# A change to a kernel

A Trainium2 kernel in raw Bass for eight cores. Each change is traced through the code before it is run; then its result is given, and at the end why.

## The inputs

From the reference program:

~~~python
D_MODEL = 1024
BATCH = 1
SEQ = 512
DEPTH = 1
HEAD_DIM = 64
MIX_WIDTH = D_MODEL
FOX_WIDTH = MIX_WIDTH // 2
NSA_WIDTH = MIX_WIDTH - FOX_WIDTH
FOX_HEADS = FOX_WIDTH // HEAD_DIM
NSA_HEADS = NSA_WIDTH // HEAD_DIM
NSA_KV_HEADS = 2
NSA_GROUP = NSA_HEADS // NSA_KV_HEADS
NSA_KV_WIDTH = NSA_KV_HEADS * HEAD_DIM
Q_BLOCK = 128
CMP_BLOCK = 32
CMP_STRIDE = 16
CMP_HIDDEN = 2 * HEAD_DIM
SLC_BLOCK = 64
N_SELECT = 16
WINDOW = 512
ROPE_THETA = 10000.0
RMS_EPS = 1e-6
SLC_RATIO = SLC_BLOCK // CMP_STRIDE
CMP_PAD_LEFT = CMP_BLOCK // CMP_STRIDE - 1
N_OVERLAP = (SLC_BLOCK + CMP_BLOCK) // CMP_STRIDE - 1
IN_SPLITS = (FOX_WIDTH, FOX_WIDTH, FOX_WIDTH, FOX_HEADS, FOX_WIDTH,
             NSA_WIDTH, NSA_KV_WIDTH, NSA_KV_WIDTH, NSA_KV_WIDTH, NSA_KV_WIDTH,
             NSA_KV_WIDTH, NSA_KV_WIDTH, 3 * NSA_HEADS, NSA_WIDTH)
IN_WIDTH = 4 * FOX_WIDTH + FOX_HEADS + 2 * NSA_WIDTH + 6 * NSA_KV_WIDTH + 3 * NSA_HEADS
kernel_name = 'hybrid_fox_nsa_block'
def setup_inputs(seed: int = 0) -> dict:
    key = jax.random.key(seed)
    ks = jax.random.split(key, 16)
    f32 = jnp.float32
    def nrm(k, shape, fan_in):
        return jax.random.normal(k, shape, f32) * (fan_in ** -0.5)
    flat = CMP_BLOCK * HEAD_DIM
    return {
        'x': jax.random.normal(ks[0], (BATCH, SEQ, D_MODEL), f32),
        'c': jax.random.normal(ks[1], (BATCH, D_MODEL), f32),
        'g_pre': 1.0 + 0.05 * jax.random.normal(ks[2], (DEPTH, D_MODEL), f32),
        'g_post': 1.0 + 0.05 * jax.random.normal(ks[3], (DEPTH, D_MODEL), f32),
        'w_ada': nrm(ks[4], (DEPTH, D_MODEL, 3 * D_MODEL), D_MODEL),
        'b_ada': 0.01 * jax.random.normal(ks[5], (DEPTH, 3 * D_MODEL), f32),
        'w_in': nrm(ks[6], (DEPTH, D_MODEL, IN_WIDTH), D_MODEL),
        'b_forget': jax.random.uniform(ks[7], (DEPTH, FOX_HEADS), f32, 3.0, 6.0),
        'w_cmp_k1': nrm(ks[8], (DEPTH, flat, CMP_HIDDEN), flat),
        'w_cmp_k2': nrm(ks[9], (DEPTH, CMP_HIDDEN, HEAD_DIM), CMP_HIDDEN),
        'w_cmp_v1': nrm(ks[10], (DEPTH, flat, CMP_HIDDEN), flat),
        'w_cmp_v2': nrm(ks[11], (DEPTH, CMP_HIDDEN, HEAD_DIM), CMP_HIDDEN),
        'pe_cmp_k': 0.1 * jax.random.normal(ks[12], (DEPTH, CMP_BLOCK, HEAD_DIM), f32),
        'pe_cmp_v': 0.1 * jax.random.normal(ks[13], (DEPTH, CMP_BLOCK, HEAD_DIM), f32),
        'w_out': nrm(ks[14], (DEPTH, MIX_WIDTH, D_MODEL), MIX_WIDTH),
    }
def setup_inputs(seed=0):
    import zlib
    import numpy as np
    out = dict(_drawn_inputs(seed))
    spreads = {}
    factors = {'b_ada': 4.216, 'pe_cmp_k': 8.0, 'pe_cmp_v': 3.267}
    for name, (base, spread) in spreads.items():
        noise = np.random.default_rng([zlib.crc32(name.encode()), seed]).standard_normal(out[name].shape)
        drawn = base * np.exp(spread * noise) if base else spread * noise
        out[name] = jnp.asarray(drawn.astype(out[name].dtype))
    for name, factor in factors.items():
        out[name] = (out[name] * factor).astype(out[name].dtype)
    return out
~~~

## The kernel

This version passes the check below. Parts that the changes do not touch are left out, as marked.

~~~python
from contextlib import ExitStack
import concourse.bass as bass
from concourse import mybir
F32 = mybir.dt.float32
R32 = mybir.dt.float32r
ALU = mybir.AluOpType
ACT = mybir.ActivationFunctionType
AX_X = mybir.AxisListType.X
NCORES = 8
P = 128
SEQ = 512
DM = 1024
HD = 64
OWN = SEQ // NCORES
NT = SEQ // P
KD = DM // P
FOX_W = DM // 2
FOX_H = FOX_W // HD
NSA_H = FOX_H
NPAIR = FOX_H // 2
KV_W = 2 * HD
CMP_BLOCK, CMP_STRIDE = 32, 16
NCMP = (SEQ - CMP_BLOCK) // CMP_STRIDE + 1
NC = NCMP + 1
KC = CMP_BLOCK * HD // P
XW = SEQ + OWN
EPS = 1e-6
NEG = -1.0e30
QSCALE = HD ** -0.5
C_FQ, C_FK, C_FV, C_FF = 0, FOX_W, 2 * FOX_W, 3 * FOX_W
C_FZ = C_FF + FOX_H
C_NQ = C_FZ + FOX_W
C_KC = C_NQ + FOX_W
C_VC, C_KS, C_VS, C_KW, C_VW = (C_KC + i * KV_W for i in range(1, 6))
C_NG = C_KC + 6 * KV_W
C_NZ = C_NG + 3 * NSA_H
V_C, V_GPRE, V_BSHIFT, V_BSCALE, V_PEK, V_PEV, V_END = 0, 8, 16, 24, 32, 64, 96
K_ID, K_PAIR, K_CMASK, K_END = 0, P, 2 * P, 2 * P + NC
T_KC, T_KS, T_KW, T_VC, T_FK0, T_FK1 = range(6)
W6 = 6 * P
VN_W = 2 * KV_W + FOX_H
W2ND = 2 * P + VN_W
UNITS = []
# ... lines 44 to 49 left out
UNIT = {u: n for n, u in enumerate(UNITS)}
WIDTH = dict(ada=1024, w6=W6, wq=1024, w2nd=W2ND, w1k=1024, w1v=1024, fv=FOX_W, gate=1024, wz=1024, wo=1024)
NRAW = 11
SPLIT = [u for u in UNITS if u[0] in ("w6", "w2nd", "fv")]
SPLITN = {u: n for n, u in enumerate(SPLIT)}
NSPLIT = 4
XPARTS = ((0, 2), (2, 4), (4, 6), (6, 7), (7, 8))
XPIECE = (0, 0, 1, 1, 2, 2, 3, 4)
INST = [(2 * j + g, b) for j in range(2) for b in range(2) for g in range(2)] + [(j, None) for j in range(NPAIR)]
NI = len(INST)
N_NSA = 2 * NPAIR
def landed(u):
    return 16 * (UNIT[u] // NRAW + 1)
def core_program(nc, d):
    with ExitStack() as ctx:
        def sb(name, shape, dt=F32, scope=None):
            return (scope or ctx).enter_context(nc.sbuf_tensor(name, shape, dt))
        def sem(name):
            return ctx.enter_context(nc.semaphore(name))
        bank = [ctx.enter_context(nc.psum_tensor(f"bank{i}", [P, 512], F32)) for i in range(8)]
        ADA_BANK, MISC_BANK, RSTD_BANK, AWAKE_BANK = bank[6], bank[7], bank[5], bank[4]
        OWN_SUM, OWN_RSTD = MISC_BANK[0:OWN, 2 * P:2 * P + 1], MISC_BANK[:, 2 * P + OWN:2 * P + 2 * OWN]
        Q_BANK, NG_BANK, Z_BANK = bank[6], bank[7], bank[2]
        S_BANK, PT_BANK, ON_BANK, C_BANK = bank[4:6], bank[6], bank[7], bank[3]
        OF_BANK, YT_BANK, G_BANK, OUT_BANK = (bank[0], bank[3]), bank[1], bank[7], (bank[2], bank[4])
        ZT_BANK = bank[0][:, 256:512]
# ... lines 76 to 113 left out
        pc = sb("pc", [P, NPAIR, NC])
        pcs = sb("pcs", [P, 3, NPAIR])
        pcT = sb("pcT", [P, P])
        negm = sb("negm", [P, 2])
        rowsum = sb("rowsum", [P, NI])
        rinv = sb("rinv", [P, NI])
        ssq = sb("ssq", [P, 3])
        rstd_o = sb("rstd_o", [P, 1])
        mhalf = sb("mhalf", [P, NT + 1])
        rows = sb("rows", [P, 2, 512])
        xres = sb("xres", [P, 512])
        yT = sb("yT", [P, NPAIR, P])
        sz = sb("sz", [P, 512])
        with ExitStack() as early:
            xT = sb("xT", [P, KD, SEQ], F32, early)
            rstd = sb("rstd", [P, SEQ], F32, early)
            own_sq = sb("own_sq", [P, OWN], F32, early)
            ada_sb = sb("ada_sb", [P, 2 * P], F32, early)
            ada_col = sb("ada_col", [P, 2], F32, early)
            var = sb("var", [P, NT + 1], F32, early)
            rstd_col = sb("rstd_col", [P, NT + 1], F32, early)
            ident32 = sb("ident32", [P, 32], F32, early)
            with ExitStack() as stats:
                sq_even = sb("sq_even", [P, 2, SEQ], F32, stats)
                sq_odd = sb("sq_odd", [P, 2, SEQ], F32, stats)
            x_own = sb("x_own", [P, KD, OWN], F32, early)
            h32 = sb("h32", [P, SEQ], F32, early)
        with ExitStack() as mid:
            t_swap = sb("t_swap", [P, 3, SEQ], F32, mid)
            k32 = sb("k32", [P, 3, SEQ], F32, mid)
            B = sb("B", [P, 2, KC, 2, NCMP], F32, mid)
            qa = sb("qa", [P, NPAIR, HD], F32, mid)
            qb = sb("qb", [P, NPAIR, HD], F32, mid)
        with ExitStack() as late:
            prob = sb("prob", [P, 2, SEQ], F32, late)
            pT = sb("pT", [P, 2, SEQ], F32, late)
            vf = sb("vf", [P, NT, FOX_W], F32, late)
            y = sb("y", [P, 2 * NPAIR, HD], F32, late)
            gg = sb("gg", [P, 512], F32, late)
            gacc = sb("gacc", [P, 1024], F32, late)
            o_sb = sb("o_sb", [P, 512], F32, late)
            fz = sb("ff_z", [FOX_H, SEQ], F32, late)
            fe = sb("ff_e", [FOX_H, SEQ], F32, late)
        ctx.enter_context(nc.sbuf_tensor("region", [P, 7680], F32))
        with ExitStack() as ffs:
            mask_raw = sb("mask_raw", [P, SEQ], F32, ffs)
            selm_raw = sb("selm_raw", [P, NPAIR + 1, P], F32, ffs)
        fc = sb("ff_c", [FOX_H, SEQ])
        cum_hi0 = sb("cum_hi0", [FOX_H, SEQ], R32)
        raw_landed = [sem(f"raw_landed{i}") for i in range(NRAW)]
        cols_in, kon_in, cs_in, small_in, mask_in, rows_in, xres_in, ng_in, xo_in = (sem(n) for n in (
            "cols_in", "kon_in", "cs_in", "small_in", "mask_in", "rows_in", "xres_in", "ng_in", "xo_in"))
        x_in = [sem(f"x_in{i}") for i in range(len(XPARTS))]
        fills_done, consts_done = sem("fills_done"), sem("consts_done")
        even_done, odd_done, sq_summed, ident_in, osq_own = (sem(n) for n in (
            "even_done", "odd_done", "sq_summed", "ident_in", "osq_own"))
        var_ready, var_done, root_done, rstd_ready, rstd_done = (sem(n) for n in (
            "var_ready", "var_done", "root_done", "rstd_ready", "rstd_done"))
        tanhc_done, silc_done = sem("tanhc_done"), sem("silc_done")
        ada_ready, ada_copied, col_ready, mod_done, xn_done = (sem(n) for n in (
            "ada_ready", "ada_copied", "col_ready", "mod_done", "xn_done"))
        h_hi_done, own_done, h32_done, h_cut = (sem(n) for n in ("h_hi_done", "own_done", "h32_done", "h_cut"))
        hi_done, split_done, split_used = sem("hi_done"), sem("split_done"), sem("split_used")
        acc_ready, acc_copied, fk_lo_done = sem("acc_ready"), sem("acc_copied"), sem("fk_lo_done")
        fk_ready, fk_hi_done = sem("fk_ready"), sem("fk_hi_done")
        swapped, cos_done = sem("swapped"), sem("cos_done")
        sin_done, k32_done, nk_hi_done, nk_done = (sem(n) for n in ("sin_done", "k32_done", "nk_hi_done", "nk_done"))
        q_used, ng_ready, ng_tanh, gates_done = (sem(n) for n in ("q_used", "ng_ready", "ng_tanh", "gates_done"))
        qfox_done, qnsa_done, qT_ready, q_hi_done, q_cut = (sem(n) for n in (
            "qfox_done", "qnsa_done", "qT_ready", "q_hi_done", "q_cut"))
        kw_sin_done, bv_done, bk_done = sem("kw_sin_done"), sem("bv_done"), sem("bk_done")
        hid_mid, hid_rows, hid_copied, hid_ready, hid_tanh, hid_done, hid4_done = (sem(n) for n in (
            "hid_mid", "hid_rows", "hid_copied", "hid_ready", "hid_tanh", "hid_done", "hid4_done"))
        kc2_ready, kcb_hi_done, kcb_done, vc2_ready, vcz_done = (sem(n) for n in (
            "kc2_ready", "kcb_hi_done", "kcb_done", "vc2_ready", "vcz_done"))
        vn_ready, vn_act, vn_dve, fv_ready, fv_act, fv_dve = (sem(n) for n in (
            "vn_ready", "vn_act", "vn_dve", "fv_ready", "fv_act", "fv_dve"))
        ffT_ready, ff_abs, ff_e, ff_ln, ff_cum, ff_hi, ff_hi0, ff_lo = (sem(n) for n in (
            "ffT_ready", "ff_abs", "ff_e", "ff_ln", "ff_cum", "ff_hi", "ff_hi0", "ff_lo"))
        sc_ready, c_masked, c_shift, c_exp, c_prob, pcT_ready, pcT_copied = (sem(n) for n in (
            "sc_ready", "c_masked", "c_shift", "c_exp", "c_prob", "pcT_ready", "pcT_copied"))
        s_ready, max_done, exp_done, pt_ready, pt_copied, pv_done = (sem(n) for n in (
            "s_ready", "max_done", "exp_done", "pt_ready", "pt_copied", "pv_done"))
        cmp_ready, y_mixed = sem("cmp_ready"), sem("y_mixed")
        gate_acc, g_ready, gg_done = sem("gate_acc"), sem("g_ready"), sem("gg_done")
        z_used, z_tanh, sz_done, zT_ready, yn_done = (sem(n) for n in ("z_used", "z_tanh", "sz_done", "zT_ready", "yn_done"))
        y_done, yT_ready, yT_done, o_ready = (sem(n) for n in ("y_done", "yT_ready", "yT_done", "o_ready"))
        osq_done, osum_ready, ovar_done, orstd_done, omul_done, o_done, stored = (sem(n) for n in (
            "osq_done", "osum_ready", "ovar_done", "orstd_done", "omul_done", "o_done", "stored"))
        dve_own = sem("dve_own")
        ident = kon[:, K_ID:K_ID + P]
        released = {}
        for _k in range(KD):
            released["ada", 2 * _k], released["ada", 2 * _k + 1] = (ada_ready, _k + 1), (ada_ready, _k + 1)
            released["wq", _k] = (q_used, _k + 1)
            released["gate", _k] = (gate_acc, _k + 1)
            released["wz", _k] = (z_used, _k + 1)
        for _w, kind in enumerate(("w1k", "w1v")):
            released[kind, 0] = (hid_mid, _w + 1)
            released[kind, 1] = (hid_rows, _w + 1)
        for u in SPLIT:
            released[u] = (split_done, SPLITN[u] + 1)
        def wait_split_slot(eng, n):
            if n >= NSPLIT:
                eng.wait_ge(split_used, n - NSPLIT + 1)
        def block_inputs(eng, which, done):
            pe0 = (V_PEK, V_PEV)[which]
            for g in range(2):
                rows_g = slice(HD * g, HD * g + HD)
                for par in range(2):
                    if which == 0:
                        src = bass.AP(tensor=k32, offset=HD * g * 3 * SEQ + T_KC * SEQ + par,
                                      ap=[[3 * SEQ, HD], [2, KC], [CMP_STRIDE, NCMP]])
                    else:
                        src = bass.AP(tensor=bank[T_VC], offset=HD * g * 512 + par,
                                      ap=[[512, HD], [2, KC], [CMP_STRIDE, NCMP]])
                    pe = vecT[rows_g, pe0 + KC * par:pe0 + KC * par + KC].unsqueeze(2).to_broadcast([HD, KC, NCMP])
# ... lines 231 to 235 left out
        def _(sp):
            for i, (k0, k1) in enumerate(XPARTS):
                sp.dma_start(xT[:, k0:k1, :], d["xT"][:, k0:k1, 0:SEQ]).then_inc(x_in[i], 16)
            for n, u in enumerate(UNITS):
                if n >= NRAW:
# ... lines 241 to 244 left out
                if u == ("w6", 5):
                    sp.wait_ge(var_done, NT)
                    sp.dma_start(x_own[:, :, :], d["xT"][:, :, SEQ:XW]).then_inc(xo_in, 16)
                if u == ("w6", 7):
                    sp.dma_start(kon[:, P:K_END], d["consts"][:, P:K_END]).then_inc(kon_in, 16)
# ... lines 250 to 259 left out
                    sp.dma_start(selm_raw[:, :, :], d["selm"]).then_inc(mask_in, 16)
                if u == ("gate", 7):
                    sp.dma_start(rows[:, :, :], d["rows"]).then_inc(rows_in, 16)
                    sp.dma_start(xres[:, :], d["x_own"]).then_inc(xres_in, 16)
            sp.wait_ge(o_done, 1)
            sp.dma_start(d["out"], o_sb[:, :]).then_inc(stored, 16)
            sp.wait_ge(stored, 16)
        @block.gpsimd
        def _(pool):
            pool.memset(ones[:, :], 1.0).then_inc(fills_done, 1)
            pool.memset(mhalf[:, :], -0.5).then_inc(fills_done, 1)
            pool.memset(q_bd[:, :, :], 0.0).then_inc(fills_done, 1)
            pool.memset(vcz[:, :, :], 0.0).then_inc(fills_done, 1)
            pool.memset(hid[:, :, :], 0.0).then_inc(fills_done, 1)
            pool.memset(hsum[:, :], 0.0).then_inc(fills_done, 1)
            pool.wait_ge(fills_done, 2)
            for m in (0, 2):
                pool.wait_ge(var_done, m + 2)
                pool.tensor_tensor(rstd_col[:, m:m + 2], var[:, m:m + 2], mhalf[:, m:m + 2], ALU.pow).then_inc(root_done, 1)
            def low(n):
                u = SPLIT[n]
                w = WIDTH[u[0]]
                pool.wait_ge(hi_done, n + 1)
                s = n % NSPLIT
                pool.tensor_tensor(w_lo[:, s, 0:w], raw[:, UNIT[u] % NRAW, 0:w], w_hi[:, s, 0:w].bitcast(F32),
                                   ALU.subtract).then_inc(split_done, 1)
            def sine(i):
                pool.wait_ge(cs_in, 32)
                pool.wait_ge(swapped, 4 * i + 4)
                pool.tensor_tensor(t_swap[:, i, :], t_swap[:, i, :], cs[:, 1, :], ALU.mult).then_inc(sin_done, 1)
            for n in range(7):
                low(n)
            pool.wait_ge(var_done, NT + 1)
            pool.tensor_tensor(rstd_col[0:OWN, NT:NT + 1], var[0:OWN, NT:NT + 1], mhalf[0:OWN, NT:NT + 1], ALU.pow)\
                .then_inc(root_done, 1)
            low(7)
            sine(T_KC)
            sine(T_KS)
            for n in range(KD, KD + 4):
                low(n)
            pool.wait_ge(k32_done, 1)
            pool.wait_ge(sin_done, 2)
            block_inputs(pool, 0, bk_done)
            for n in range(KD + 4, len(SPLIT)):
                low(n)
            pool.wait_ge(ovar_done, 1)
            pool.tensor_tensor(rstd_o[:, :], ssq[:, 2:3], mhalf[:, 0:1], ALU.pow).then_inc(orstd_done, 1)
        @block.scalar
        def _(act):
            act.dma_start(vecT[:, :], d["vec_cols"]).then_inc(cols_in, 16)
            act.dma_start(ident, d["consts"][:, 0:P]).then_inc(ident_in, 16)
            act.wait_ge(cols_in, 16)
            act.activation(silc[:, 1, :], vecT[:, V_C:V_C + KD], ACT.Tanh, scale=0.5).then_inc(tanhc_done, 1)
            for j in range(KD // 2):
                act.wait_ge(x_in[XPIECE[2 * j]], 16)
                if j >= 2:
                    act.wait_ge(sq_summed, 2 * j - 3)
                act.activation(sq_even[:, j % 2, :], xT[:, 2 * j, :], ACT.Square).then_inc(even_done, 1)
            def high(n):
                u = SPLIT[n]
                w = WIDTH[u[0]]
                act.wait_ge(raw_landed[UNIT[u] % NRAW], landed(u))
                wait_split_slot(act, n)
                act.activation(w_hi[:, n % NSPLIT, 0:w], raw[:, UNIT[u] % NRAW, 0:w], ACT.Copy).then_inc(hi_done, 1)
            for c in range(KD):
                high(c)
                act.wait_ge(xn_done, c + 1)
                act.wait_ge(mod_done, 2 * c + 2)
                n = SEQ // 2 if c == 0 else SEQ
                act.activation(h_hi[:, c, 0:n], xT[:, c, 0:n], ACT.Identity, bias=shift[:, c:c + 1], scale=amul[:, c:c + 1])\
                   .then_inc(h_hi_done, 1)
                if c == 0:
                    act.activation(rstd[:, :], RSTD_BANK[:, :], ACT.Copy).then_inc(rstd_done, 1)
                if c == 5:
                    act.wait_ge(xo_in, 16)
                    act.activation(sq_odd[:, 0, :].rearrange("p (k t) -> p k t", k=KD), x_own[:, :, :], ACT.Square)\
                       .then_inc(osq_own, 1)
            act.wait_ge(own_done, 1)
            def swap_quarters(i):
                act.wait_ge(acc_ready, i + 1)
                for q in range(4):
                    act.activation(t_swap[32 * q:32 * q + 32, i, :], bank[i][32 * (q ^ 1):32 * (q ^ 1) + 32, :], ACT.Copy)\
                       .then_inc(swapped, 1)
            swap_quarters(T_KC)
            for j in range(2):
                if j == 0:
                    act.wait_ge(acc_ready, T_FK0 + 1)
                else:
                    act.wait_ge(split_used, KD)
                act.activation(fk_hi[:, j, :], bank[T_FK0 + j][:, :], ACT.Copy).then_inc(acc_copied, 1)
            swap_quarters(T_KS)
            high(8)
            high(9)
            high(10)
            high(11)
            def q_high(half):
                act.wait_ge(qT_ready, half + 1)
                n = (NPAIR, 2)[half]
                act.activation(q_hi[:, 4 * half:4 * half + n, :].rearrange("p j e -> p (j e)"),
                               bank[6 + half][:, 0:n * P], ACT.Copy, scale=(1.0, -1.0)[half]).then_inc(q_hi_done, 1)
            def nk_high(b):
                act.wait_ge(k32_done, b + 2)
                act.activation(nk_hi[:, b, :], k32[:, T_KS + b, :], ACT.Copy).then_inc(nk_hi_done, 1)
            def hid_copy(which):
                act.wait_ge(hid_rows, which + 1)
                for h in range(2):
                    r = slice(HD * h, HD * h + 2 * NCMP)
                    act.activation(hsum[r, :], bank[7][r, 0:P], ACT.Copy).then_inc(hid_copied, 1)
            def hid_act(which):
                act.wait_ge(hid_ready, which + 1)
                if which:
                    act.wait_ge(kc2_ready, 1)
                act.activation(hid[:, :, 0:NCMP], bank[7][:, 0:2 * NCMP].rearrange("p (g n) -> p g n", g=2),
                               ACT.Tanh, scale=0.5).then_inc(hid_tanh, 1)
            act.wait_ge(fills_done, 6)
            act.wait_ge(q_used, KD)
            for h in range(2):
# ... lines 377 to 417 left out
            def pT_copy(s):
                act.wait_ge(pt_ready, s + 1)
                if s >= 2:
                    act.wait_ge(pv_done, s - 1)
                act.activation(pT[:, s % 2, :], PT_BANK[:, :], ACT.Copy).then_inc(pt_copied, 1)
            def yT_copy(n):
                act.wait_ge(yT_ready, max(n, 1))
                act.activation(yT[:, n, :], YT_BANK[:, n * P:n * P + P], ACT.Copy, scale=0.5).then_inc(yT_done, 1)
            for s in range(NI + 1):
                if s >= 1:
                    pT_copy(s - 1)
                if s == 1:
                    act.wait_ge(pcT_ready, 1)
                    act.activation(pcT[:, :], PT_BANK[:, 0:P], ACT.Copy).then_inc(pcT_copied, 1)
                if s < NI:
                    act.wait_ge(max_done, s + 1)
                    if s >= 2:
                        act.wait_ge(pt_ready, s - 1)
                    src, sign = (prob[:, s % 2, :], -1.0) if s < N_NSA else (S_BANK[s % 2][:, :], 1.0)
                    act.activation(prob[:, s % 2, :], src, ACT.Exp, bias=negm[:, s % 2:s % 2 + 1], scale=sign,
                                   accum_out=rowsum[:, s:s + 1]).then_inc(exp_done, 1)
                if 18 + s < len(SPLIT):
                    high(18 + s)
                if s == 2:
                    act.wait_ge(ff_abs, 1)
                    act.activation(fe[:, :], fe[:, :], ACT.Exp, scale=-1.0).then_inc(ff_e, 1)
                    act.wait_ge(ff_e, 1)
                    act.activation(fe[:, :], fe[:, :], ACT.Ln, bias=1.0).then_inc(ff_ln, 1)
                if s == 5:
                    act.wait_ge(ff_cum, 1)
                    act.activation(cum_hi0[:, :], fc[:, :], ACT.Copy, scale=-1.0).then_inc(ff_hi0, 1)
                    act.activation(mask_f[HD:HD + FOX_H, :], fc[:, :], ACT.Copy, scale=-1.0).then_inc(ff_hi, 1)
                if s == N_NSA - 1:
                    for m in range(2):
                        act.wait_ge(fv_ready, m + 1)
                        act.activation(vf[:, m, :], bank[m][:, :], ACT.Copy).then_inc(fv_act, 1)
                if s == N_NSA + 2:
                    act.wait_ge(z_used, KD)
                    act.activation(sz[:, :], Z_BANK[:, :], ACT.Tanh, scale=0.5).then_inc(z_tanh, 1)
                if s == N_NSA + 2:
                    yT_copy(0)
                    yT_copy(1)
            for n in range(2, NPAIR):
                yT_copy(n)
            for half in range(2):
                act.wait_ge(o_ready, half + 1)
                act.activation(o_sb[:, 256 * half:256 * half + 256], OUT_BANK[half][:, 0:256], ACT.Square,
                               accum_out=ssq[:, half:half + 1]).then_inc(osq_done, 1)
        @block.vector
        def _(dve):
            def link(ins):
                link.n += 1
                ins.then_inc(dve_own, 1)
                dve.wait_ge(dve_own, link.n)
            link.n = 0
            dve.wait_ge(ident_in, 16)
            link(dve.tensor_reduce(ident32[:, :], ident.rearrange("p (g t) -> p t g", g=4), AX_X, ALU.add))
            dve.wait_ge(cols_in, 16)
            dve.tensor_scalar(bscale1[:, :], vecT[:, V_BSCALE:V_BSCALE + KD], 1.0, None, ALU.add)
            dve.wait_ge(tanhc_done, 1)
            link(dve.scalar_tensor_tensor(silc[:, 0, :], silc[:, 1, :], 1.0, vecT[:, V_C:V_C + KD], ALU.add, ALU.mult))
            dve.tensor_scalar(silc[:, 0, :], silc[:, 0, :], 0.5, None, ALU.mult).then_inc(silc_done, 1)
            for j in range(KD // 2):
                dve.wait_ge(x_in[XPIECE[2 * j + 1]], 16)
                if j >= 2:
                    dve.wait_ge(sq_summed, 2 * j - 2)
                x_odd = xT[:, 2 * j + 1, :]
                dve.tensor_tensor(sq_odd[:, j % 2, :], x_odd, x_odd, ALU.mult).then_inc(odd_done, 1)
            def ada_copy(c):
                dve.wait_ge(ada_ready, c + 1)
                dve.tensor_copy(ada_sb[:, :], ADA_BANK[:, 0:2 * P]).then_inc(ada_copied, 1)
            dve.wait_ge(var_ready, 1)
            for m in range(NT):
                dve.tensor_tensor_reduce(out=sq_even[:, 0, 32 * m:32 * m + 32], in0=bank[0][:, 32 * m:32 * m + 32], in1=ident32[:, :],
                                         scale=1.0 / DM, scalar=EPS, op0=ALU.mult, op1=ALU.add,
                                         accum_out=var[:, m:m + 1]).then_inc(var_done, 1)
            dve.wait_ge(silc_done, 1)
            def normalise(c):
                dve.wait_ge(rstd_done, 1)
                dve.tensor_tensor(xT[:, c, :], xT[:, c, :], rstd[:, :], ALU.mult).then_inc(xn_done, 1)
            def modulation(c):
                dve.wait_ge(col_ready, c + 1)
                link(dve.tensor_reduce(ada_col[:, :], MISC_BANK[:, 0:2 * P].rearrange("p (i j r) -> p i j r", i=2, j=4)[:, :, :, 0],
                                       AX_X, ALU.add))
                dve.tensor_scalar(shift[:, c:c + 1], ada_col[:, 0:1], vecT[:, V_BSHIFT + c:V_BSHIFT + c + 1], None,
                                  ALU.add).then_inc(mod_done, 1)
                dve.tensor_scalar(amul[:, c:c + 1], ada_col[:, 1:2], bscale1[:, c:c + 1],
                                  vecT[:, V_GPRE + c:V_GPRE + c + 1], ALU.add, ALU.mult).then_inc(mod_done, 1)
            def cut_h(c):
                dve.wait_ge(mod_done, 2 * c + 2)
                dve.wait_ge(xn_done, c + 1)
                if c == 0:
                    n = SEQ // 2
                    dve.scalar_tensor_tensor(h_hi[:, 0, n:SEQ], xT[:, 0, n:SEQ], amul[:, 0:1], shift[:, 0:1].to_broadcast([P, SEQ - n]),
                                             ALU.mult, ALU.add).then_inc(h_hi_done, 1)
                dve.tensor_scalar(h32[:, :], xT[:, c, :], amul[:, c:c + 1], shift[:, c:c + 1], ALU.mult, ALU.add).then_inc(h32_done, 1)
                dve.wait_ge(h32_done, c + 1)
                dve.wait_ge(h_hi_done, c + 2)
                dve.tensor_tensor(h_lo[:, c, :], h32[:, :], h_hi[:, c, :].bitcast(F32), ALU.subtract).then_inc(h_cut, 1)
            dve.wait_ge(rstd_ready, 1)
            dve.tensor_tensor(xT[:, 0, :], xT[:, 0, :], RSTD_BANK[:, :], ALU.mult).then_inc(xn_done, 1)
            ada_copy(0)
            for c in range(KD):
                modulation(c)
                cut_h(c)
                if c + 1 < KD:
                    normalise(c + 1)
                    ada_copy(c + 1)
                if c == 5:
                    dve.wait_ge(osq_own, 1)
                    dve.tensor_reduce(own_sq[:, :], sq_odd[:, 0, :].rearrange("p (k t) -> p t k", k=KD), AX_X, ALU.add)\
                       .then_inc(osq_own, 1)
                elif c == 6:
                    dve.wait_ge(var_ready, 2)
                    dve.tensor_scalar(var[0:OWN, NT:NT + 1], OWN_SUM, 1.0 / DM, EPS, ALU.mult, ALU.add).then_inc(var_done, 1)
            dve.wait_ge(xo_in, 16)
            dve.wait_ge(rstd_ready, 2)
            link(dve.tensor_tensor(x_own[:, :, :], x_own[:, :, :], OWN_RSTD.unsqueeze(1).to_broadcast([P, KD, OWN]), ALU.mult))
            link(dve.tensor_tensor(x_own[:, :, :], x_own[:, :, :], amul[:, :].unsqueeze(2).to_broadcast([P, KD, OWN]), ALU.mult))
            dve.tensor_tensor(h_own[:, :, :], x_own[:, :, :], shift[:, :].unsqueeze(2).to_broadcast([P, KD, OWN]), ALU.add)\
               .then_inc(own_done, 1)
            def rope_cos(i):
                dve.wait_ge(cs_in, 32)
                dve.wait_ge(swapped, 4 * i + 4)
                dve.tensor_tensor(k32[:, i, :], bank[i][:, :], cs[:, 0, :], ALU.mult).then_inc(cos_done, 1)
            def rope_sum(i):
                dve.wait_ge(sin_done, i + 1)
                dve.wait_ge(cos_done, i + 1)
                dve.tensor_tensor(k32[:, i, :], k32[:, i, :], t_swap[:, i, :], ALU.add).then_inc(k32_done, 1)
# ... lines 547 to 573 left out
            def q_low(half):
                dve.wait_ge(q_hi_done, half + 1)
                n = (NPAIR, 2)[half]
                s = slice(4 * half, 4 * half + n)
                dve.scalar_tensor_tensor(q_lo[:, s, :].rearrange("p j e -> p (j e)"), bank[6 + half][:, 0:n * P], (1.0, -1.0)[half],
                                         q_hi[:, s, :].rearrange("p j e -> p (j e)").bitcast(F32), ALU.mult, ALU.subtract)\
                   .then_inc(q_cut, 1)
            def hid_dve(which):
                dve.wait_ge(hid_tanh, which + 1)
                dve.scalar_tensor_tensor(hid[:, :, 0:NCMP], hid[:, :, 0:NCMP], 1.0,
                                         bank[7][:, 0:2 * NCMP].rearrange("p (g n) -> p g n", g=2), ALU.add, ALU.mult)\
                   .then_inc(hid_done, 1)
# ... lines 586 to 588 left out
            def nk_low(b):
                dve.wait_ge(nk_hi_done, b + 1)
                dve.tensor_tensor(nk_lo[:, b, :], k32[:, T_KS + b, :], nk_hi[:, b, :].bitcast(F32), ALU.subtract)\
                   .then_inc(nk_done, 1)
# ... lines 593 to 616 left out
            for m in range(2, NT):
                if m < NT - 1:
                    dve.wait_ge(vn_ready, m + 1)
                else:
                    dve.wait_ge(split_used, 2 * KD)
                dve.tensor_copy(vnf[:, m, :], bank[m][:, 0:VN_W]).then_inc(vn_dve, 1)
# ... lines 623 to 634 left out
            def compressed_rest():
                dve.wait_ge(c_exp, 1)
                link(dve.tensor_reduce(pcs[:, 1, :], pc[:, :, :], AX_X, ALU.add))
                link(dve.tensor_scalar(pcs[:, 1, :], pcs[:, 1, :], 1e-30, None, ALU.max))
                link(dve.reciprocal(pcs[:, 2, :], pcs[:, 1, :]))
                dve.wait_ge(gates_done, 1)
                g = gates[:, :].rearrange("p (i b) -> p i b", b=3)[:, :, 0]
                link(dve.tensor_tensor(pcs[:, 2, :], pcs[:, 2, :], g, ALU.mult))
                dve.tensor_tensor(pc[:, :, :], pc[:, :, :], pcs[:, 2, :].unsqueeze(2).to_broadcast([P, NPAIR, NC]),
                                  ALU.mult).then_inc(c_prob, 1)
            def forget_logits():
                dve.wait_ge(small_in, 64)
                dve.wait_ge(ffT_ready, 1)
                link(dve.tensor_scalar(fz[:, :], bank[7][0:FOX_H, :], bf[:, 0:1], None, ALU.add))
                dve.scalar_tensor_tensor(fe[:, :], fz[:, :], -1.0, fz[:, :], ALU.mult, ALU.max).then_inc(ff_abs, 1)
            def forget_sigmoids():
                dve.wait_ge(ff_ln, 1)
                link(dve.scalar_tensor_tensor(fz[:, :], fz[:, :], 0.0, fe[:, :], ALU.min, ALU.subtract))
                link(dve.memset(fe[:, :], 1.0))
            def forget_sums():
                dve.tensor_tensor_scan(fc[:, :], fe[:, :], fz[:, :], 0.0, ALU.mult, ALU.add).then_inc(ff_cum, 1)
            def gate_add(k):
                u = ("gate", k)
                dve.wait_ge(raw_landed[UNIT[u] % NRAW], landed(u))
                src = raw[:, UNIT[u] % NRAW, :]
                if k == 0:
                    dve.tensor_scalar(gacc[:, :], src, silc[:, 0, 0:1], None, ALU.mult).then_inc(gate_acc, 1)
                    return
                dve.wait_ge(gate_acc, k)
                dve.scalar_tensor_tensor(gacc[:, :], src, silc[:, 0, k:k + 1], gacc[:, :], ALU.mult, ALU.add)\
                   .then_inc(gate_acc, 1)
# ... lines 666 to 687 left out
            def gated_nsa():
                dve.wait_ge(yT_done, 2)
                dve.wait_ge(zT_ready, 1)
                yn = yT[:, 0:2, :].rearrange("p n t -> p (n t)")
                dve.tensor_tensor(yn, yn, ZT_BANK, ALU.mult).then_inc(yn_done, 1)
            def gated_fox(half):
                dve.wait_ge(exp_done, N_NSA + 2 * half + 2)
                r = slice(N_NSA + 2 * half, N_NSA + 2 * half + 2)
                link(dve.reciprocal(rinv[:, r], rowsum[:, r]))
                dve.wait_ge(pv_done, N_NSA + 2 * half + 2)
                for i in (2 * half, 2 * half + 1):
                    last = dve.scalar_tensor_tensor(y[:, i, :], OF_BANK[half][:, HD * i:HD * i + HD],
                                                    rinv[:, N_NSA + i:N_NSA + i + 1], sz[:, HD * i:HD * i + HD],
                                                    ALU.mult, ALU.mult)
                last.then_inc(y_done, 1)
            for s in range(NI):
# ... lines 704 to 707 left out
                if b is None:
                    dve.tensor_reduce(negm[:, s % 2:s % 2 + 1], S_BANK[s % 2][:, :], AX_X, ALU.max, negate=True)\
                       .then_inc(max_done, 1)
                else:
                    if s >= 2:
                        dve.wait_ge(pt_ready, s - 1)
# ... lines 714 to 728 left out
                if s == N_NSA - 1:
                    for m in range(2, NT):
                        if m < NT - 1:
                            dve.wait_ge(fv_ready, m + 1)
                        else:
                            dve.wait_ge(split_used, 3 * KD)
                        dve.tensor_copy(vf[:, m, :], bank[m][:, :]).then_inc(fv_dve, 1)
# ... lines 736 to 759 left out
            dve.scalar_tensor_tensor(o_sb[:, :], o_sb[:, :], rstd_o[:, 0:1], xres[:, :], ALU.mult, ALU.add)\
               .then_inc(o_done, 1)
        @block.tensor
        def _(pe):
            def mm3(dst, l_hi, l_lo, r_hi, r_lo, start, stop):
                pe.matmul(dst, l_hi, r_hi, start=start, stop=False)
                pe.matmul(dst, l_hi, r_lo, start=False, stop=False)
                return pe.matmul(dst, l_lo, r_hi, start=False, stop=stop)
            def wait_raw(u):
                pe.wait_ge(raw_landed[UNIT[u] % NRAW], landed(u))
                return raw[:, UNIT[u] % NRAW, :]
            def wait_split(u):
                pe.wait_ge(split_done, SPLITN[u] + 1)
                return SPLITN[u] % NSPLIT
            def spread_roots(ms):
                for m in ms:
                    last = pe.matmul(RSTD_BANK[:, m * P:m * P + P], rstd_col[:, m:m + 1].to_broadcast([P, P]), ident,
                                     start=True, stop=True)
                return last
            def ada_half(c, half):
                w = wait_raw(("ada", 2 * c + half))
                for j in range(4):
                    k = 4 * half + j
                    last = pe.matmul(ADA_BANK[32 * j:32 * j + 32, 0:2 * P], silc[:, 0, k:k + 1].to_broadcast([P, 32]),
                                     w[:, 256 * j:256 * j + 256], start=(half == 0), stop=(half == 1))
                return last
            def ada(c):
                pe.wait_ge(ada_copied, c)
                ada_half(c, 0)
                ada_half(c, 1).then_inc(ada_ready, 1)
            def columns(c):
                pe.wait_ge(ada_copied, c + 1)
                if c:
                    pe.wait_ge(mod_done, 2 * c)
                if c == 7:
                    pe.wait_ge(var_done, NT + 1)
                for i in range(2):
                    last = pe.transpose(MISC_BANK[:, i * P:i * P + P], ada_sb[:, i * P:i * P + P], ident)
                last.then_inc(col_ready, 1)
            def keep_awake(n):
                pe.wait_ge(fills_done, 3)
                for _ in range(n):
                    pe.matmul(AWAKE_BANK[:, 0:P], q_bd[:, 0, :], q_bd[:, 0, :], start=True, stop=True)
            def square_sums(src, first, last_one):
                for g in range(4):
                    last = pe.matmul(bank[0][32 * g:32 * g + 32, 0:P], ones[:, 0:32],
                                     src.rearrange("p (m g t) -> p g m t", m=NT, g=4)[:, g], start=first, stop=last_one)
                return last
            def own_sums():
                pe.wait_ge(osq_own, 2)
                pe.wait_ge(mod_done, 14)
                pe.matmul(OWN_SUM, own_sq[:, :], ones[:, 0:1], start=True, stop=True).then_inc(var_ready, 1)
            def own_spread():
                pe.wait_ge(root_done, 3)
                pe.wait_ge(mod_done, 16)
                pe.matmul(OWN_RSTD, rstd_col[0:OWN, NT:NT + 1].to_broadcast([OWN, P]), kon[0:OWN, K_ID:K_ID + OWN],
                          start=True, stop=True).then_inc(rstd_ready, 1)
            pe.wait_ge(fills_done, 3)
            keep_awake(12)
            for j in range(KD // 2):
                pe.wait_ge(even_done, j + 1)
                square_sums(sq_even[:, j % 2, :], j == 0, False).then_inc(sq_summed, 1)
                pe.wait_ge(odd_done, j + 1)
                last = square_sums(sq_odd[:, j % 2, :], False, j == KD // 2 - 1)
                if j < KD // 2 - 1:
                    last.then_inc(sq_summed, 1)
                    keep_awake(2)
                else:
                    last.then_inc(var_ready, 1)
            pe.wait_ge(ident_in, 16)
            pe.wait_ge(silc_done, 1)
            keep_awake(2)
            ada_half(0, 0)
            pe.wait_ge(root_done, 1)
            spread_roots(range(2))
            pe.wait_ge(root_done, 2)
            spread_roots(range(2, NT)).then_inc(rstd_ready, 1)
            ada_half(0, 1).then_inc(ada_ready, 1)
            columns(0)
            keep_awake(4)
            for c in range(2):
                pe.wait_ge(hi_done, c + 1)
                pe.wait_ge(h_hi_done, c + 2)
                for i in range(6):
                    if c == 0 and i == 5:
                        pe.wait_ge(rstd_done, 1)
                    pe.matmul(bank[i][:, :], w_hi[:, c, i * P:i * P + P], h_hi[:, c, :], start=(c == 0), stop=False)
                ada(c + 1)
                s = wait_split(("w6", c))
                for i in range(6):
                    pe.matmul(bank[i][:, :], w_lo[:, s, i * P:i * P + P], h_hi[:, c, :], start=False, stop=False)
                    if i == 3:
                        columns(c + 1)
                pe.wait_ge(h_cut, c + 1)
                for i in range(6):
                    last = pe.matmul(bank[i][:, :], w_hi[:, s, i * P:i * P + P], h_lo[:, c, :], start=False, stop=False)
                last.then_inc(split_used, 1)
            ada(3)
            for c in range(2, KD):
                s = wait_split(("w6", c))
                pe.wait_ge(h_cut, c + 1)
                for i in range(6):
                    w = slice(i * P, i * P + P)
                    last = mm3(bank[i][:, :], w_hi[:, s, w], w_lo[:, s, w], h_hi[:, c, :], h_lo[:, c, :], False, c == KD - 1)
                    if c == KD - 1 and i < 5:
                        last.then_inc(acc_ready, 1)
                    if c == 2 and i == 0:
                        columns(3)
                    if c + 2 < KD and i == 2:
                        ada(c + 2)
                    if c == 5 and i == 3:
                        own_sums()
                    if c == 6 and i == 3:
                        own_spread()
                    if c + 2 < KD and i == 5:
                        columns(c + 2)
                last.then_inc(split_used, 1)
            def gate_columns(k):
                return pe.matmul(NG_BANK[0:OWN, 0:3 * NSA_H], h_own[:, k, :], wng[:, k, :], start=(k == 0), stop=(k == KD - 1))
            def own_tokens(kind, k, dst, used):
                w = wait_raw((kind, k))
                for h in range(2):
                    last = pe.matmul(dst[HD * h:HD * h + HD, :], h_own[:, k, :], w[:, 512 * h:512 * h + 512],
                                     start=(k == 0), stop=(k == KD - 1))
                last.then_inc(used, 1)
            def z_part(*ks):
                pe.wait_ge(fv_dve, 1)
                for k in ks:
                    own_tokens("wz", k, Z_BANK, z_used)
# ... lines 889 to 897 left out
            def q_transposes(half):
                pe.wait_ge(qfox_done, 2)
                pe.wait_ge(qnsa_done, 1)
                if half:
                    pe.wait_ge(ng_tanh, 2)
                    for n in range(NPAIR):
                        for g in range(2):
                            r = slice(HD * g, HD * g + HD)
                            last = pe.matmul(bank[7][r, HD * n:HD * n + HD], q_n[r, n, :], kon[r, K_ID + HD * g:K_ID + HD * g + HD],
                                             start=True, stop=True)
                else:
                    for p in range(NPAIR):
                        last = pe.transpose(bank[6][:, p * P:p * P + P], q_bd[:, p, :], ident)
                last.then_inc(qT_ready, 1)
            def hidden(which):
                kind = "w1k" if which == 0 else "w1v"
                pe.wait_ge(bk_done, 4)
                pe.wait_ge(bv_done, 4)
                if which == 0:
                    pe.wait_ge(q_cut, 2)
                else:
                    pe.wait_ge(hid_done, 1)
                for kk in range(KC):
# ... lines 921 to 929 left out
            def hidden_sum(which):
                pe.wait_ge(hid_copied, 2 * which + 2)
                pe.matmul(bank[7][:, 0:2 * NCMP], hsum[:, :], kon[:, K_PAIR:K_PAIR + 2 * NCMP], start=True, stop=True)\
                  .then_inc(hid_ready, 1)
            def compressed_keys():
                pe.wait_ge(small_in, 64)
                pe.wait_ge(hid_done, 1)
                pe.wait_ge(q_cut, 2)
                pe.matmul(bank[6][:, 0:2 * NC], w2k[:, :, :].rearrange("p a n -> p (a n)"),
                          hid[:, :, :].rearrange("p g n -> p (g n)"), start=True, stop=True).then_inc(kc2_ready, 1)
            def compressed_values():
                pe.wait_ge(hid4_done, 2)
                pe.wait_ge(kcb_done, 2)
                for g in range(2):
                    last = pe.matmul(bank[6][:, HD * g:HD * g + HD],
                                     hid4[:, g, :, :].rearrange("p i n -> p (i n)"), w2v[:, :],
                                     start=True, stop=True)
                last.then_inc(vc2_ready, 1)
# ... lines 948 to 961 left out
            def fox_key_tiles(k, s):
                for j in range(2):
                    if k == 0:
                        pe.wait_ge(fk_lo_done, j + 1)
                    w = slice(j * P, j * P + P)
                    last = mm3(bank[4 + j][:, :], w_hi[:, s, w], w_lo[:, s, w], h_hi[:, k, :], h_lo[:, k, :],
                               k == 0, k == KD - 1)
                    if k == KD - 1:
                        last.then_inc(fk_ready, 1)
                return last
            for k in range(KD):
                s = wait_split(("w2nd", k))
                if k < KD - 1:
                    value_tiles(k, s)
                    fox_key_tiles(k, s).then_inc(split_used, 1)
                else:
                    fox_key_tiles(k, s)
                    value_tiles(k, s).then_inc(split_used, 1)
# ... lines 980 to 993 left out
            def forget_transposes():
                pe.wait_ge(vn_act, 2)
                pe.wait_ge(vn_dve, 2)
                pe.wait_ge(hid_done, 2)
                for m in range(NT):
                    last = pe.transpose(bank[7][0:FOX_H, m * P:m * P + P], vnf[:, m, 2 * KV_W:VN_W], ident)
                last.then_inc(ffT_ready, 1)
# ... lines 1001 to 1008 left out
            def native_scores(s):
# ... lines 1010 to 1012 left out
                if s == 0:
                    pe.wait_ge(c_masked, 2)
                else:
                    pe.wait_ge(max_done, s)
                for n, (q, k) in enumerate(((q_hi, nk_hi), (q_lo, nk_hi), (q_hi, nk_lo))):
# ... lines 1018 to 1022 left out
            def scores(s):
                i, b = INST[s]
                pe.wait_ge(consts_done, 4)
                pe.wait_ge(ff_hi, 1)
                pe.wait_ge(ff_lo, 1)
                if s < N_NSA + 2:
                    pe.wait_ge(max_done, s - 1)
                else:
                    pe.wait_ge(exp_done, s - 1)
                dst = S_BANK[s % 2][:, :]
                mm3(dst, q_hi[:, i, :], q_lo[:, i, :], fk_hi[:, i, :], fk_lo[:, i, :], True, False)
                pe.matmul(dst, selm_r[:, i, :], mask_f[:, :], start=False, stop=True).then_inc(s_ready, 1)
            def transposes(s):
                pe.wait_ge(exp_done, s + 1)
                if s == 0:
                    pe.wait_ge(vcz_done, NPAIR)
                else:
                    pe.wait_ge(pt_copied, s)
                if s == 1:
                    pe.wait_ge(pcT_copied, 1)
                for kt in range(NT):
                    last = pe.transpose(PT_BANK[:, kt * P:kt * P + P], prob[:, s % 2, kt * P:kt * P + P], ident)
                last.then_inc(pt_ready, 1)
# ... lines 1046 to 1068 left out
            def compressed_products():
                pe.wait_ge(pcT_copied, 1)
                pe.wait_ge(vcz_done, NPAIR)
                pe.wait_ge(fv_dve, 2)
                pe.matmul(C_BANK[:, 0:NPAIR * HD], pcT[:, :], vcz[:, :, :].rearrange("p i e -> p (i e)"), start=True, stop=True)\
                  .then_inc(cmp_ready, 1)
# ... lines 1075 to 1088 left out
            def gate_sum():
                pe.wait_ge(gate_acc, KD)
                pe.wait_ge(y_mixed, 1)
                for h in range(2):
                    last = pe.matmul(G_BANK[HD * h:HD * h + HD, :], ones[:, 0:HD], gacc[:, 512 * h:512 * h + 512],
                                     start=True, stop=True)
                last.then_inc(g_ready, 1)
            def native_transposes():
                pe.wait_ge(y_mixed, 1)
                pe.wait_ge(fv_act, 2)
                for n in range(2):
                    for g in range(2):
                        for a in range(2):
                            r = slice(HD * a, HD * a + HD)
                            last = pe.matmul(YT_BANK[r, n * P + HD * g:n * P + HD * g + HD], y[r, NPAIR + 2 * n + g, :],
                                             kon[r, K_ID + HD * a:K_ID + HD * a + HD], start=True, stop=True)
                last.then_inc(yT_ready, 1)
            def gate_transposes():
                pe.wait_ge(sz_done, 1)
                for n in range(2):
                    last = pe.transpose(ZT_BANK[:, n * P:n * P + P], sz[:, 256 + n * P:256 + n * P + P], ident)
                last.then_inc(zT_ready, 1)
            def y_transposes(n):
                pe.wait_ge(y_done, n - 1)
                pe.wait_ge(yT_done, n)
                p = 2 * n - NPAIR
                pe.transpose(YT_BANK[:, n * P:n * P + P], y[:, p:p + 2, :].rearrange("p j e -> p (j e)"), ident)\
                  .then_inc(yT_ready, 1)
            def project(k, halves=(0, 1)):
                w = wait_raw(("wo", k))
                if k < 4:
                    pe.wait_ge(yn_done, 1)
                else:
                    pe.wait_ge(yT_done, k // 2 + 1)
                pe.wait_ge(sz_done, 1)
# ... lines 1124 to 1187 left out
def _rope_tables(np):
    inv = (1.0 / (np.float32(10000.0) ** (np.arange(0, HD, 2, dtype=np.float32) / np.float32(HD)))).astype(np.float32)
    ang = np.arange(SEQ, dtype=np.float32)[:, None] * inv[None, :]
    return np.cos(ang).astype(np.float32), np.sin(ang).astype(np.float32)
def _core_constants(np, core):
# ... lines 1193 to 1201 left out
    kon[:, K_PAIR:K_PAIR + P] = np.tile(np.eye(OWN), (2, 2))
# ... lines 1203 to 1206 left out
def _selectors(np):
    s = np.zeros((P, NPAIR + 1, P), np.float32)
    s[0:OWN] = np.tile(np.eye(OWN, dtype=np.float32), (1, 2))[:, None, :]
    for j in range(NPAIR):
        for a in range(2):
            s[[HD + 2 * j + a, 96 + 2 * j + a], j, HD * a:HD * a + HD] = 1.0
    return s
def kernel(**inputs):
# ... lines 1215 to 1221 left out
    def cols(*parts):
        return cont(np.concatenate([chunks(w_in[:, c0:c0 + w]) for c0, w in parts], 2))
    def paired(c_fox, c_nsa):
        order = []
        for h in range(2):
            order += [(c_fox + (2 * j + h) * HD, HD) for j in range(NPAIR)]
            order += [(c_nsa + (NPAIR * h + i) * HD, HD) for i in range(NPAIR)]
        return cols(*order)
# ... lines 1230 to 1234 left out
    for grp in (1, 0):
        for g in range(2):
            for h in range(2):
                first, second = ((2 * (2 * g) + h, 2 * (2 * g + 1) + h) if grp == 0
                                 else (2 * g + NPAIR * h, 2 * g + 1 + NPAIR * h))
                wo.append(np.concatenate([heads_out[grp, first], heads_out[grp, second]]))
    w1 = lambda w: cont(w.reshape(2, KC // 2, P, P).transpose(0, 2, 1, 3).reshape(2, P, 1024))
    ng = w_in[:, C_NG:C_NG + 3 * NSA_H]
    xT = x.T.reshape(KD, P, SEQ).transpose(1, 0, 2)
    cos, sin = _rope_tables(np)
    positions = lambda v: np.tile(v.reshape(KC, 2, HD).transpose(2, 1, 0).reshape(HD, 2 * KC), (2, 1))
    row_pair = lambda v: np.repeat(v.reshape(2, 1, 512), OWN, 1).reshape(P, 512)
    given = dict(
# ... lines 1248 to 1257 left out
        rope_k=cont(np.stack([np.tile(cos.T, (4, 1)), np.concatenate([-sin.T, sin.T, -sin.T, sin.T])], 1)),
        selm=_selectors(np))
    maps = []
    for core in range(NCORES):
        own = slice(core * OWN, (core + 1) * OWN)
        m = dict(given)
        m["xT"] = cont(np.concatenate([xT, xT[:, :, own]], 2))
        m["x_own"] = cont(x[own].reshape(OWN, 2, 512).transpose(1, 0, 2).reshape(P, 512))
        m.update(_core_constants(np, core))
        maps.append(m)
    nc = bacc.Bacc("TRN2", target_bir_lowering=False, num_devices=1)
    d = {n: nc.dram_tensor("in_" + n, v.shape, mybir.dt.from_np(v.dtype), kind="ExternalInput").ap() for n, v in maps[0].items()}
    d["out"] = nc.dram_tensor("out", (P, 512), F32, kind="ExternalOutput").ap()
# ... lines 1271 to 1275 left out
~~~

## The check

Each version is built for the chip and then run in the instruction-level simulator with its race detector on. The run must end, and the outputs must be finite and agree with the reference within bounds. A version can fail by a data race, a semaphore race, a deadlock, NaN or inf, wrong values, a read of memory that it has not written, or a refusal by the build. The simulator fills memory that was never written with NaN and refuses most reads of bytes that still belong to an earlier tile.

## Change 1, to the kernel above

~~~diff
--- before.py
+++ after.py
@@ -315,6 +315,9 @@
                 if j >= 2:
                     act.wait_ge(sq_summed, 2 * j - 3)
                 act.activation(sq_even[:, j % 2, :], xT[:, 2 * j, :], ACT.Square).then_inc(even_done, 1)
+            act.wait_ge(x_in[XPIECE[KD - 1]], 16)
+            act.wait_ge(sq_summed, 4)
+            act.activation(sq_odd[:, 1, SEQ // 2:SEQ], xT[:, KD - 1, SEQ // 2:SEQ], ACT.Square).then_inc(odd_done, 1)
             def high(n):
                 u = SPLIT[n]
                 w = WIDTH[u[0]]
@@ -481,8 +484,9 @@
                 dve.wait_ge(x_in[XPIECE[2 * j + 1]], 16)
                 if j >= 2:
                     dve.wait_ge(sq_summed, 2 * j - 2)
-                x_odd = xT[:, 2 * j + 1, :]
-                dve.tensor_tensor(sq_odd[:, j % 2, :], x_odd, x_odd, ALU.mult).then_inc(odd_done, 1)
+                n = SEQ // 2 if j == KD // 2 - 1 else SEQ
+                x_odd = xT[:, 2 * j + 1, 0:n]
+                dve.tensor_tensor(sq_odd[:, j % 2, 0:n], x_odd, x_odd, ALU.mult).then_inc(odd_done, 1)
             def ada_copy(c):
                 dve.wait_ge(ada_ready, c + 1)
                 dve.tensor_copy(ada_sb[:, :], ADA_BANK[:, 0:2 * P]).then_inc(ada_copied, 1)
@@ -815,15 +819,16 @@
                 pe.matmul(OWN_RSTD, rstd_col[0:OWN, NT:NT + 1].to_broadcast([OWN, P]), kon[0:OWN, K_ID:K_ID + OWN],
                           start=True, stop=True).then_inc(rstd_ready, 1)
             pe.wait_ge(fills_done, 3)
-            keep_awake(12)
+            keep_awake(17)
             for j in range(KD // 2):
                 pe.wait_ge(even_done, j + 1)
                 square_sums(sq_even[:, j % 2, :], j == 0, False).then_inc(sq_summed, 1)
-                pe.wait_ge(odd_done, j + 1)
+                pe.wait_ge(odd_done, j + 1 + j // 3)
                 last = square_sums(sq_odd[:, j % 2, :], False, j == KD // 2 - 1)
                 if j < KD // 2 - 1:
                     last.then_inc(sq_summed, 1)
-                    keep_awake(2)
+                    if j < KD // 2 - 2:
+                        keep_awake(2)
                 else:
                     last.then_inc(var_ready, 1)
             pe.wait_ge(ident_in, 16)
~~~

### Trace

1. The diff, in order.
   - Scalar queue: after the even-square loop, a wait on `x_in[XPIECE[KD - 1]]`, a wait `sq_summed >= 4`, and a new Square of `xT[:, 7, 256:512]` into `sq_odd[:, 1, 256:512]`, which increments `odd_done`.
   - Vector queue: the trip j = 3 writes only `sq_odd[:, 1, 0:256]`; trips 0 to 2 stay 512 wide.
   - Tensor queue: `keep_awake(12)` becomes `keep_awake(17)`; the wait on `odd_done` becomes `j + 1 + j // 3`; `keep_awake(2)` is skipped at j = 2.

2. Operands of the new activation. The source is SBUF `xT` and the destination is SBUF `sq_odd`, F32, 128 partitions, 256 elements, with the function Square already used in that loop. `XPARTS` has five pieces and `XPIECE[7] = 4`, which is chunk (7, 8). `x_in[4]` reaches 16 when that DMA has landed, so the read is of landed bytes. Nothing new is allocated. The operands are legal.

3. Coverage. At j = 3 `n = SEQ // 2 = 256`, so Vector writes columns 0 to 255 and Scalar writes 256 to 511. `square_sums(sq_odd[:, 1, :], ...)` reads all 512. There is no gap and no overlap.

4. Values of `sq_summed`, run by hand on the tensor queue. j = 0: even gives 1, odd gives 2. j = 1: even gives 3, odd gives 4. j = 2: even gives 5, odd gives 6. j = 3: even gives 7, and the odd group increments `var_ready` instead. All increments are attached to matmuls, and the Trainium skill's TensorE page says that matmuls complete in program order, so value 4 means the read of `sq_odd[:, 1, :]` at j = 1 is complete.

5. Does the new write overwrite slot 1 too early? Its previous reader is the odd group of j = 1. `act.wait_ge(sq_summed, 4)` covers it. Vector's j = 3 write has `sq_summed >= 2 * 3 - 2 = 4`, the same. The slot reuse closes.

6. Values waited for on `odd_done`. j = 0: 0 + 1 + 0 = 1. j = 1: 2. j = 2: 2 + 1 + 0 = 3. j = 3: 3 + 1 + 1 = 5. The producers are four Vector increments and one Scalar increment, total 5. At j = 3 all five are needed, so both halves must be written whichever comes last. That wait is sound.

7. Can a cycle form? Scalar's new instruction needs value 4 of `sq_summed`, which comes from j = 1 and needs `even_done >= 2` and `odd_done >= 2`. Scalar's own even squares supply the first and Vector's trips 0 and 1 the second. Scalar's own j = 3 even square needs `sq_summed >= 3`. Nothing in the chain needs the new increment before it is issued. The queue reaches j = 3 on Tensor, so no deadlock.

8. Is the wait at j = 2, `odd_done >= 3`, met only by Vector's third increment? Before it, Vector increments for j = 0 and 1 give 2. The third should come from `dve.tensor_tensor(sq_odd[:, 0, 0:512], ...)` with j = 2, which waits for `x_in[XPIECE[5]] = x_in[2]` and `sq_summed >= 2`. The Scalar increment needs `x_in[4]` at 16 and `sq_summed >= 4`, plus the earlier trips of its own queue.

9. Is there any edge from Vector's j = 2 completion to Scalar's new instruction? Value 4 of `sq_summed` follows the odd group of j = 1, which follows only Vector's trip 1. Scalar's trip j = 2 waits for `sq_summed >= 1` and `x_in[2]`; its trip j = 3 waits for `sq_summed >= 3` and `x_in[3]`. None is incremented by, or after, Vector's trip 2. The first value of `sq_summed` meant to follow Vector's trip 2 is 6, after the odd group of j = 2. The wait on 4 stops two short of it. So there is no edge.

10. Consequence. Once `sq_summed` is 4, Vector's trip 2 may still be in flight while Scalar's new Square finishes. `odd_done` goes 2 to 3 by Scalar's increment, and `pe.wait_ge(odd_done, 3)` passes. The even group of j = 2 may already be through, since `even_done >= 3` is independent of Vector. The odd group of j = 2 then reads `sq_odd[:, 0, :]` with Vector's write unfinished. The wait can be met by either of two unordered increments.

11. Could timing hide it? Usually Vector's trip 2 comes early, since it needs only value 2 and chunk 5, while the Scalar instruction also needs the last input piece. That makes right numbers likely in a plain run, but it does not order the increments, and a race detector judges the order.

12. Compare `h_hi_done`, also incremented by two engines. Scalar's c = 1 increment waits `xn_done >= 2`, from `normalise(1)`, issued on Vector after `cut_h(0)`, in which `dve.wait_ge(h_hi_done, 2)` passes first. Scalar's c = 1 increment is therefore ordered there after the two c = 0 increments. `odd_done` has no such wait.

13. Remaining places. `keep_awake` matmuls write `AWAKE_BANK`, bank 4, from `q_bd`, filled before `fills_done >= 3` as the three earlier fills on the Pool queue are counted. Bank 4's next use is the `start=True` matmul of c = 0 on the same queue. Changing the count touches no semaphore. The late normalise of `xT[:, 7, :]` follows `rstd_done`, behind the new read through `odd_done >= 5`, `var_ready`, the roots and `rstd_ready`. The later Square into `sq_odd[:, 0, :]` at c = 5 is far behind the sums. These close.

14. Weighing. Step 10 is the only fault. Its direct form is a wait for 3 on `odd_done` that the Scalar or the Vector increment can meet; the unordered read of `sq_odd[:, 0, :]` follows from it. The ambiguous wait comes first, and the values would probably be right on the timed schedule. The forecast is a semaphore race on `odd_done`, with a data race on `sq_odd` as the next most likely report.

Verdict before the run: it fails with a semaphore race (chance of passing: 6 in 100).

### Result

The version failed with a semaphore race.

~~~text
SemaphoreRace: Activation (I-314) increments semaphore 128:odd_done from 4 to 5 and is not ordered after PE (I-1007)'s wait for it >= 3, which can be met by DVE (I-581) (incremented it to 3) and also by this update: on hardware the wait may pass after either.
~~~

## Trying a fix

Steps 8 to 10 found this fault: Activation's I-314, shown taking `odd_done` from 4 to 5, can also meet PE's wait `>= 3` (I-1007) before DVE's I-581. A Scalar wait for `odd_done >= 3` supplies the missing edge, without waiting for PE's sums.

~~~diff
--- before.py
+++ after.py
@@ -318,4 +318,5 @@
             act.wait_ge(x_in[XPIECE[KD - 1]], 16)
             act.wait_ge(sq_summed, 4)
+            act.wait_ge(odd_done, 3)
             act.activation(sq_odd[:, 1, SEQ // 2:SEQ], xT[:, KD - 1, SEQ // 2:SEQ], ACT.Square).then_inc(odd_done, 1)
             def high(n):
~~~

The new wait can be met only by Vector's first three increments, so Scalar's increment is ordered after those that PE's wait for 3 counts. The wait for 5 still needs all five. Vector's third trip needs `x_in[2]` and `sq_summed >= 2`, neither of which depends on the new Square, so no cycle forms. The wait for 4 still protects slot 1. The remaining risk is a fault that the first message hid; `h_hi_done` is already ordered. Chance of passing: 93 in 100.

The patched version passed the check.

The run confirms that `act.wait_ge(odd_done, 3)` clears the report with the change intact; the patched version was not run on a chip. The patch cures the fault. It gives up the overlap of Scalar's new Square, and of what follows it on that queue, with Vector's trip 2. "without waiting for PE's sums" is true only of those from j = 2 on: `act.wait_ge(sq_summed, 4)` remains. Raising that wait to 6 would also give an edge, but a later one.

## Why change 1 failed

The deciding rule is settled from the tools' source: an increment that a wait for at least a count did not count is safe when it is ordered after the wait, or after the increments that the wait counted. Before change 1 Vector alone incremented `odd_done`, and its queue order protected every wait.

A chip can be harmed: if Scalar's increment came first, the j = 2 sums could read `sq_odd[:, 0, :]` while it still held some j = 0 squares, giving a wrong rstd. That needs a late Vector trip; not run.

The trace in hindsight. Steps 9 and 10 decided it and hold. The result bears on step 11: in the reported run Vector supplied 3, and the checker still objected. Step 14's alternative, a data race on `sq_odd`, was not reported; in the patched version it is closed, since `odd_done >= 3` then implies Vector's trip 2. No step rested on left-out lines.

To carry over. When half of one trip's work moves to another engine and increments the same semaphore, check every lower wait on it, not only the final total: the new increment must be ordered after each lower wait it could meet in another's place, or after the increments which that wait counts, or have its own semaphore.
